# One adaptive-norm layer mixing GLA and RWKV heads, then convolutional FFN

A Trainium2 kernel in Tile, and a series of changes to it. Each change is traced through the code, then its result is given.

The kernel works on 2048 tokens as four blocks of 512, and on the mixers as 16 units of 128 tokens. The generator `stage_b` projects a block into the DRAM tiles `pd`, and `fill` advances it in pieces between other work. For each unit `rwkv_p`, `rwkv_i` and `rwkv_j` build the RWKV matrices and a triangular inverse, `rwkv_s` runs the RWKV state, `gla` runs one gated-linear-attention chunk, and the results go to `mixd`. `stage_d` multiplies `mixd` by `w_out` with weights and activations split into `hi` and `lo` parts, and a second phase runs the convolutional feed-forward network and the final norm. No semaphore is written by hand: the scheduler orders engines and DMAs from the reads and writes of each tile, and the tag slots bound how far work can run ahead.

## The inputs

The reference program's inputs, by name, type and shape:

~~~text
x: float32 [1, 2048, 1024]
c: float32 [1, 1024]
ada_w: float32 [1, 1024, 6144]
ada_b: float32 [1, 6144]
norm_mix_g: float32 [1, 1024]
w_in: float32 [1, 1024, 3344]
w_in_vres: float32 [0, 1024, 32]
gla_gk_up: float32 [1, 16, 256]
gla_gk_b: float32 [1, 256]
gla_norm_g: float32 [1, 128]
rwkv_mu: float32 [1, 1792]
rwkv_mu_vres: float32 [0, 32]
w_lora_up: float32 [1, 64, 512]
w0: float32 [1, 512]
a_lora_up: float32 [1, 64, 512]
a0: float32 [1, 512]
g_lora_up: float32 [1, 128, 512]
v_lora_up: float32 [0, 32, 512]
v0: float32 [0, 512]
k_k: float32 [1, 512]
k_a: float32 [1, 512]
r_k: float32 [1, 8, 64]
gn_g: float32 [1, 512]
gn_b: float32 [1, 512]
w_out: float32 [1, 1024, 1024]
norm_ffn_g: float32 [1, 1024]
ffn_up: float32 [1, 1024, 5632]
ffn_conv_w: float32 [1, 3, 5632]
ffn_conv_b: float32 [1, 5632]
ffn_down: float32 [1, 2816, 1024]
final_g: float32 [1024]
~~~

## The kernel

This version passes the check below. Parts that the changes do not touch are left out, as marked.

~~~python
from contextlib import ExitStack
import numpy as np
import concourse.bass as bass
import concourse.tile as tile
from concourse import mybir
from concourse._compat import with_exitstack
F32 = mybir.dt.float32
F32R = mybir.dt.float32r
BF16 = mybir.dt.bfloat16
U32 = mybir.dt.uint32
AF = mybir.ActivationFunctionType
ALU = mybir.AluOpType
P = 128
D = 1024
KT = 8
NB = 512
CQ = 128
NC_ = 2
NH = 22
DFF = 2816
EPS = 1e-6
GN_EPS = 64e-5
DECAY = float(np.exp(-0.5))
TQ, TK, TV, TG, TZ, TR, TRK, TRV, TWA, TPG = 0, 2, 4, 8, 12, 13, 17, 21, 25, 26
NPROJ = 27
_CL = {}
# ... lines 27 to 31 left out
NCST = _off
def constants():
    c = np.zeros((P, NCST), np.float32)
    def put(name, a):
        o, w = _CL[name]
        a = np.asarray(a, np.float32).reshape(a.shape[0], -1)
        assert a.shape[1] == w
        c[:a.shape[0], o:o + w] = a
# ... lines 40 to 67 left out
    w.append(t <= p)
    put("wlev", np.stack(w, 1))
    return c
_VL = {}
_off = 0
# ... lines 73 to 77 left out
NVEC = _off
@with_exitstack
def hybrid_kernel(ctx, tc, x, cst, vec, c_row, ada_t, w_in, w_z, gk_up, wa_up, g_up,
                  w_out, ffn_up, ffn_down, out, T=2048):
    nc = tc.nc
    NBLK = T // NB
    V = nc.vector
    A = nc.scalar
    G = nc.gpsimd
    PE = nc.tensor
    const = ctx.enter_context(tc.tile_pool(name="const", bufs=1))
    dram = ctx.enter_context(tc.tile_pool(name="dram", bufs=1, space=bass.MemoryType.DRAM))
    ph1 = ExitStack()
    pools = {"psum": ph1.enter_context(tc.tile_pool(name="psum1", bufs=2, space=bass.MemoryType.PSUM)), "g": 2}
    def transpose(out, in_):
        PE.transpose(out=out, in_=in_, identity=ident)
    def gbank():
        return pools["psum"].tile([P, 512], F32, name="g_bank", tag="g", bufs=pools["g"])
    def bank(tag):
        return pools["psum"].tile([P, 512], F32, name=tag + "_bank", tag=tag, bufs=2)
    vt = const.tile([P, NVEC], F32, name="vt")
    nc.sync.dma_start(out=vt, in_=vec)
    def vcol(name, k=0, n=1):
        o, w = _VL[name]
        return vt[:, o + k:o + k + n]
    c0 = _CL["wlev"][0]
    ct = const.tile([P, c0], F32, name="ct")
    nc.sync.dma_start(out=ct, in_=cst[:, 0:c0])
    def cc(name):
        o, w = _CL[name]
        return ct[:, o:o + w]
    ident = cc("ident")
    mhalf = const.tile([P, 8], F32, name="mhalf")
    V.memset(mhalf, -0.5)
    proj = [[None] * NPROJ for _ in range(NBLK)]
    groups = ((TQ, 2), (TK, 2), (TV, 4), (TG, 4), (TZ, 1), (TR, 4), (TRK, 4), (TRV, 4), (TWA, 1), (TPG, 1))
    pd = [{t0: dram.tile([P, n, NB], F32, name=f"proj_{b}_{t0}") for t0, n in groups} for b in range(NBLK)]
    mixd = [dram.tile([P, 8, NB], F32, name=f"mix_{b}") for b in range(NBLK)]
    x2d = [dram.tile([P, KT, NB], F32, name=f"x2_{b}") for b in range(NBLK)]
    mod = const.tile([P, 48], F32, name="mod")
    rn2 = const.tile([P, NBLK, 4], F32, name="rn2")
    ones1 = const.tile([P, 1], F32, name="ones1")
    V.memset(ones1, 1.0)
    pools["w"] = ph1.enter_context(tc.tile_pool(name="wp1", bufs=2))
    pools["np"], pools["nst"], pools["nhl"], pools["nev"] = 2, 5, 3, 2
    pools["h"] = ph1.enter_context(tc.tile_pool(name="hp1", bufs=1))
    split_n = [0]
    class Weights:
        def __init__(self, src, split=True, cols=1024):
            n = pools["np"]
            step = 1024 // n
            self.step = step
            self.st, self.hi, self.lo = [], [], []
            for i in range((cols + step - 1) // step):
                w = min(step, cols - i * step)
                t = pools["w"].tile([P, step], F32, name="w_st", tag="wst", bufs=pools["nst"])
                nc.sync.dma_start(out=t[:, 0:w], in_=src[:, i * step:i * step + w])
                self.st.append(t)
                if split:
                    hi = pools["w"].tile([P, step], F32R, name="w_hi", tag="whi", bufs=pools["nhl"])
                    lo = pools["w"].tile([P, step], F32R, name="w_lo", tag="wlo", bufs=pools["nhl"])
                    A.copy(out=hi[:, 0:w], in_=t[:, 0:w])
                    split_n[0] += 1
                    eng = G if split_n[0] % 3 == 0 else V
                    eng.tensor_tensor(out=lo[:, 0:w], in0=t[:, 0:w], in1=hi[:, 0:w].bitcast(F32), op=ALU.subtract)
                    self.hi.append(hi)
                    self.lo.append(lo)
        def cut(self, which, a, n):
            i = a // self.step
            return which[i][:, a - i * self.step:a - i * self.step + n]
        def pair(self, a, n):
            return self.cut(self.hi, a, n), self.cut(self.lo, a, n)
    stage_tags = (("rw_bk", 1), ("rw_rbk", 2), ("rw_t", 2), ("gl_vg", 1), ("rw_rbk", 2), ("rw_t", 2), ("gl_kl", 1), ("gl_d", 1))
    acc2 = const.tile([P, 96], F32, name="ada_acc")
    def ada_dots(f0, f1, first):
        for ft in range(f0, f1):
            if first:
                tag, nb_ = stage_tags[ft % len(stage_tags)]
                w = cp.tile([P, D], F32, name="ada_st", tag=tag, bufs=nb_)
                nc.sync.dma_start(out=w, in_=ada_t[ft])
                ws = [w[:, 0:NB], w[:, NB:D]]
            else:
                ws = Weights(ada_t[ft], split=False).st
            for i in range(2):
# ... lines 162 to 167 left out
    def finish_mod(at, gname):
        V.scalar_tensor_tensor(out=mod[:, at:at + 8], in0=mod[:, at:at + 8], scalar=1.0, in1=vcol(gname, 0, 8), op0=ALU.add, op1=ALU.mult)
    def rstd_tok(r, sums):
        ps = gbank()
        for t in range(4):
            PE.matmul(out=ps[:, t:t + 1], lhsT=sums[:, t * P:(t + 1) * P], rhs=ones1, start=True, stop=True)
        V.tensor_scalar(out=r, in0=ps[:, 0:4], scalar1=1.0 / D, scalar2=EPS, op0=ALU.mult, op1=ALU.add)
        G.tensor_tensor(out=r, in0=r, in1=mhalf[:, 0:4], op=ALU.pow)
    def spread(np_, r):
        ps = gbank()
        for t in range(4):
            PE.matmul(out=ps[:, t * P:(t + 1) * P], lhsT=r[:, t:t + 1].broadcast_to([P, P]), rhs=ident, start=True, stop=True)
        rb = np_.tile([P, NB], F32, name="rbc", tag="ns", bufs=1)
        A.copy(out=rb, in_=ps)
        return rb
    def add_square(np_, acc, src, first, eng):
        if first:
            A.activation(out=acc, in_=src, func=AF.Square)
        else:
            sq = np_.tile([P, NB], F32, name="x_sq", tag="sq", bufs=1)
            A.activation(out=sq, in_=src, func=AF.Square)
            eng.tensor_tensor(out=acc, in0=acc, in1=sq, op=ALU.add)
    def modulate(np_, src, r, at, hi, lo):
        rb = spread(np_, r)
        for k in range(KT):
            xk = np_.tile([P, NB], F32, name="x_k", tag="xt", bufs=2)
            nc.sync.dma_start(out=xk, in_=src(k))
            V.scalar_tensor_tensor(out=xk, in0=xk, scalar=mod[:, at + 8 + k:at + 9 + k], in1=rb, op0=ALU.mult, op1=ALU.mult)
            A.activation(out=hi[:, k, :], in_=xk, func=AF.Identity, bias=mod[:, at + k:at + k + 1])
            V.scalar_tensor_tensor(out=lo[:, k, :], in0=xk, scalar=mod[:, at + k:at + k + 1], in1=hi[:, k, :].bitcast(F32), op0=ALU.add, op1=ALU.subtract)
    def gemm3(ps, w, hi, lo):
        for k in range(KT):
            wh, wl = w.pair(k * P, P)
            PE.matmul(out=ps, lhsT=wh, rhs=hi[:, k, :], start=k == 0, stop=False)
            PE.matmul(out=ps, lhsT=wh, rhs=lo[:, k, :], start=False, stop=False)
            PE.matmul(out=ps, lhsT=wl, rhs=hi[:, k, :], start=False, stop=k == KT - 1)
    ap = ph1.enter_context(tc.tile_pool(name="ap", bufs=2))
    carry = const.tile([P, 14], F32, name="carry")
    G.memset(carry, 0.0)
    omu = const.tile([P, 14], F32, name="omu")
    V.tensor_scalar(out=omu, in0=vcol("mu", 0, 14), scalar1=-1.0, scalar2=1.0, op0=ALU.mult, op1=ALU.add)
    def dst_of(b, t):
        for t0, n in groups:
            if t0 <= t < t0 + n:
                return pd[b][t0][:, t - t0, :]
    def htiles():
        hi = pools["h"].tile([P, KT, NB], F32R, name="h_hi", tag="hhi")
        lo = pools["h"].tile([P, KT, NB], F32R, name="h_lo", tag="hlo")
        return hi, lo
    def stats_a(b):
        src = lambda k: x[k, :, b * NB:(b + 1) * NB]
        acc = ap.tile([P, NB], F32, name="x_ss", tag="ns", bufs=1)
        for k in range(KT):
            xk = ap.tile([P, NB], F32, name="x_k", tag="xt", bufs=2)
            nc.sync.dma_start(out=xk, in_=src(k))
            add_square(ap, acc, xk, k == 0, G)
        r = const.tile([P, 4], F32, name=f"rn1_{b}")
        rstd_tok(r, acc)
        return r
    def stage_a(b, r=None):
        src = lambda k: x[k, :, b * NB:(b + 1) * NB]
        if r is None:
            r = stats_a(b)
        hi, lo = htiles()
        modulate(ap, src, r, 0, hi, lo)
        return hi, lo
    def stage_b(b, r=None):
# ... lines 235 to 237 left out
        for t in order:
            if t == TZ:
# ... lines 240 to 247 left out
                ev = ap.tile([P, NB], F32, name="ev", tag="ev", bufs=pools["nev"])
# ... lines 249 to 254 left out
            ev = ap.tile([P, NB], F32, name="ev", tag="ev", bufs=pools["nev"])
            if t < TZ:
                    A.activation(out=ev, in_=ps, func=AF.Copy, scale=0.125 if t < TK else 1.0)
            else:
                m = t - TR
                sh = ap.tile([P, NB + 1], F32, name="sh", tag="sh")
# ... lines 261 to 265 left out
            yield
    filler = [None]
    def fill(n=1):
        for _ in range(n):
            if filler[0] is not None and next(filler[0], "end") == "end":
                filler[0] = None
    def stage_d(b):
        hi, lo = htiles()
        for k in range(KT):
            m = ap.tile([P, NB], F32, name="mx", tag="ev", bufs=pools["nev"])
            nc.sync.dma_start(out=m, in_=mixd[b][:, k, :])
            A.copy(out=hi[:, k, :], in_=m)
            V.tensor_tensor(out=lo[:, k, :], in0=m, in1=hi[:, k, :].bitcast(F32), op=ALU.subtract)
        acc = ap.tile([P, NB], F32, name="x_ss", tag="ns", bufs=1)
        for ft in range(KT):
            ps = gbank()
            gemm3(ps, Weights(w_out[ft]), hi, lo)
            xr = ap.tile([P, NB], F32, name="xr", tag="xt", bufs=2)
# ... lines 284 to 289 left out
    cp = ph1.enter_context(tc.tile_pool(name="cp", bufs=1))
    def cst1(shape, name, src=None, dt=F32):
        t = cp.tile(shape, dt, name=name)
        if src is not None:
            nc.sync.dma_start(out=t, in_=src)
        return t
    wa_up = cst1([P, 512], "wa_up", wa_up)
    g_up_sb = cst1([P, 512], "g_up_sb", g_up)
    gk_up_sb = cst1([P, 256], "gk_up_sb", gk_up)
    wlev = cst1([P, 1152], "wlev", dt=F32R)
    for i_ in range(3):
        wtmp = ap.tile([P, 384], F32, name="wtmp", tag="ev", bufs=pools["nev"])
        nc.sync.dma_start(out=wtmp, in_=cst[:, c0 + i_ * 384:c0 + (i_ + 1) * 384])
        A.copy(out=wlev[:, i_ * 384:(i_ + 1) * 384], in_=wtmp)
    w0h = cst1([P, 4], "w0h")
    V.tensor_scalar(out=w0h, in0=vcol("w0", 0, 4), scalar1=0.5, scalar2=None, op0=ALU.mult)
    a0h = cst1([P, 4], "a0h")
    V.tensor_scalar(out=a0h, in0=vcol("a0", 0, 4), scalar1=0.5, scalar2=None, op0=ALU.mult)
    kah = cst1([P, 8], "kah")
    V.tensor_scalar(out=kah[:, 0:4], in0=vcol("k_a", 0, 4), scalar1=0.5, scalar2=None, op0=ALU.mult)
    V.tensor_scalar(out=kah[:, 4:8], in0=vcol("k_a", 0, 4), scalar1=-0.5, scalar2=1.0, op0=ALU.mult, op1=ALU.add)
    gng_h = cst1([P, 1], "gng_h")
    V.tensor_scalar(out=gng_h, in0=vcol("gla_norm_g"), scalar1=0.5, scalar2=None, op0=ALU.mult)
    yfs = [cst1([P, NC_, 4, 64], f"yf{i}") for i in range(2)]
    p1s = cst1([P, 2, 4, 64], "p1s")
    qz = cst1([P, 2, 2, P], "qz")
    atf = cst1([P, 4, P], "atf")
    for t_ in yfs + [p1s, qz, atf]:
        G.memset(t_, 0.0)
    strict_b = cc("strict").unsqueeze(1)
    incl_b = cc("incl").unsqueeze(1)
    inv_m = cc("inv").bitcast(U32).unsqueeze(1).broadcast_to([P, 8, 32])
    ind = cc("ind").rearrange("p (j h) -> p j h", j=4)
    glam = cc("glam").rearrange("p (l i) -> p l i", l=7)
    glam_u = cc("glam").bitcast(U32).rearrange("p (l i) -> p l i", l=7)
    pars = (slice(0, 64), slice(64, 128))
    state = {}
    def gla(b, ch):
        cs = slice(ch * P, (ch + 1) * P)
        qk = cp.tile([P, 2, 2, P], F32, name="gl_qk", tag="gl_qk", bufs=1)
        nc.sync.dma_start(out=qk[:, 0], in_=pd[b][TQ][:, :, cs])
        nc.sync.dma_start(out=qk[:, 1], in_=pd[b][TK][:, :, cs])
        vg = cp.tile([P, 2, 4, P], F32, name="gl_vg", tag="gl_vg", bufs=1)
        nc.sync.dma_start(out=vg[:, 0], in_=pd[b][TV][:, :, cs])
        nc.sync.dma_start(out=vg[:, 1], in_=pd[b][TG][:, :, cs])
        z = cp.tile([P, P], F32, name="gl_z", tag="gl_z", bufs=1)
        nc.sync.dma_start(out=z, in_=pd[b][TZ][:, 0, cs])
        ps = bank("gl")
        PE.matmul(out=ps[:, 0:256], lhsT=z, rhs=gk_up_sb, start=True, stop=True)
        ga = cp.tile([P, 256], F32, name="gl_ga", tag="gl_ga")
        A.activation(out=ga, in_=ps[:, 0:256], func=AF.Abs)
# ... lines 341 to 343 left out
        gh = cp.tile([P, 2, 256], F32R, name="gl_gh", tag="gl_gh")
        A.copy(out=gh[:, 0], in_=ga)
        V.tensor_tensor(out=gh[:, 1], in0=ga, in1=gh[:, 0].bitcast(F32), op=ALU.subtract)
        fill()
# ... lines 348 to 350 left out
        vtk = cp.tile([P, 4, P], F32, name="gl_vt", tag="gl_vt")
        A.copy(out=vtk, in_=vps.rearrange("p (h d) -> p h d", h=4))
        dec = cp.tile([P, 2], F32, name="gl_dec", tag="gl_dec")
        ktk = cp.tile([P, 256], F32, name="gl_kt", tag="gl_kt")
        for f in range(2):
            d = cp.tile([P, 9, P], F32, name="gl_d", tag="gl_d", bufs=1)
# ... lines 357 to 362 left out
            kl = cp.tile([P, 8, P], F32, name="gl_kl", tag="gl_kl", bufs=1)
# ... lines 364 to 366 left out
            for par in range(2):
                r = slice(par * 64, par * 64 + 64)
                V.tensor_tensor(out=qz[r, f, par], in0=d[r, 8], in1=qk[r, 0, f], op=ALU.mult)
            V.tensor_copy(out=dec[:, f:f + 1], in_=d[:, 8, P - 1:P])
            kps = bank("gl")
            transpose(kps[:, 0:P], kl[:, 0, :])
            A.copy(out=ktk[:, f * P:(f + 1) * P], in_=kps[:, 0:P])
            for par in range(2):
                r = slice(par * 64, par * 64 + 64)
                atd = cp.tile([P, 64], F32, name="gl_atd", tag="gl_atd", bufs=2)
# ... lines 377 to 406 left out
        s_new = cp.tile([P, 2, P], F32, name="gl_s", tag="gl_s", bufs=2)
# ... lines 408 to 413 left out
        osb = cp.tile([P, 4, P], F32, name="gl_o", tag="gl_o")
        osq = cp.tile([P, 4, P], F32, name="gl_oq", tag="gl_oq")
        rn = cp.tile([P, 4], F32, name="gl_rn", tag="gl_rn")
# ... lines 417 to 430 left out
    def qp(name, tag=None):
        return cp.tile([P, 4, CQ], F32, name=name, tag=tag or name, bufs=1)
    def head_norm(sq, tag, pre):
# ... lines 434 to 436 left out
        rk = cp.tile([P, 8], F32, name="hn_rk", tag="hn_rk" + tag, bufs=1)
        pre(rk, ps[:, 0:8])
        G.tensor_tensor(out=rk, in0=rk, in1=mhalf, op=ALU.pow)
        rx = cp.tile([P, 8, 64], F32, name="hn_rx", tag="rw_e" if tag == "rp" else "s_tmp", bufs=1)
# ... lines 441 to 447 left out
    def rwkv_p(b, q, n):
        cs = slice(q * CQ, (q + 1) * CQ)
        K, R = qp("rw_k"), qp("rw_r")
        VV = cp.tile([P, 4, CQ], F32, name="rw_v", tag="rw_v", bufs=2)
        wa = cp.tile([P, CQ], F32, name="rw_wa", tag="rw_wa", bufs=1)
        pg = cp.tile([P, CQ], F32, name="rw_pg", tag="rw_pg", bufs=2)
# ... lines 454 to 478 left out
        for j in range(4):
            A.activation(out=kk[:, j], in_=K[:, j], func=AF.Square, scale=vcol("k_k", j))
        nx = head_norm(kk, "rp", lambda o, i: V.tensor_scalar(out=o, in0=i, scalar1=1e-24, scalar2=None, op0=ALU.max))
        for j in range(4):
            V.scalar_tensor_tensor(out=kk[:, j], in0=K[:, j], scalar=vcol("k_k", j), in1=nx[:, j], op0=ALU.mult, op1=ALU.mult)
        e65 = cp.tile([P, 4, NC_, 65], F32, name="rw_e", tag="rw_e", bufs=1)
        ec = cp.tile([P, 4, NC_], F32, name="rw_ec", tag="rw_ec", bufs=2)
# ... lines 486 to 488 left out
        eiv = lw.rearrange("p j (c t) -> p j c t", t=64)
        V.tensor_copy(out=ec, in_=e65[:, :, :, 64])
        V.tensor_tensor(out=kp_, in0=kp_, in1=K, op=ALU.mult)
        G.tensor_tensor(out=an, in0=an, in1=kk, op=ALU.mult)
# ... lines 493 to 496 left out
        T_ = cp.tile([P, NC_, 4, 3, 64], F32, name="rw_t", tag="rw_t", bufs=2)
        tv = T_.rearrange("p c j s t -> p s j c t")
        bk = cp.tile([P, NC_, 4, P], F32, name="rw_bk", tag="rw_bk", bufs=1)
        bkv = bk.rearrange("p c j t -> p j c t")
        V.tensor_tensor(out=tv[:, 2], in0=rc, in1=e65[:, :, :, 1:65], op=ALU.mult)
        for par in range(2):
            r = slice(par * 64, par * 64 + 64)
            b0, k0 = (0, 64) if par == 0 else (64, 0)
            V.tensor_tensor(out=bkv[r, :, :, k0:k0 + 64], in0=kpc[r], in1=eiv[r], op=ALU.mult)
            V.tensor_tensor(out=tv[r, par], in0=kkc[r], in1=e65[r, :, :, 0:64], op=ALU.mult)
            V.tensor_tensor(out=bkv[r, :, :, b0:b0 + 64], in0=anc[r], in1=eiv[r], op=ALU.mult)
        fill()
        mab = cp.tile([P, NC_, 4, 64], F32, name="rw_mab", tag="rw_mab", bufs=2)
        rbk = cp.tile([P, NC_, 2, 4, 64], F32, name="rw_rbk", tag="rw_rbk", bufs=2)
        sb = strict_b.broadcast_to([P, 4, 64])
        for c in range(NC_):
            pss = [bank("rp") for _ in range(2)]
            pws = [p_.rearrange("p (h s t) -> p h s t", h=4, s=2) for p_ in pss]
            for h in range(4):
                PE.matmul(out=pws[0][:, h], lhsT=bk[0:64, c, h, :], rhs=T_[0:64, c, h, 0:3:2, :], start=True, stop=True)
                PE.matmul(out=pws[1][:, h], lhsT=bk[64:128, c, h, :], rhs=T_[64:128, c, h, 1:3, :], start=True, stop=True)
            for par in range(2):
                rb, rk_ = pars[par], pars[1 - par]
                A.copy(out=mab[rb, c], in_=pws[par][rb, :, 0])
                V.tensor_tensor(out=T_[rk_, c, :, par, :], in0=pws[par][rk_, :, 0], in1=sb[rk_], op=ALU.mult)
                V.tensor_tensor(out=rbk[:, c, par], in0=pws[par][:, :, 1], in1=incl_b.broadcast_to([P, 4, 64]), op=ALU.mult)
        mv = mab.rearrange("p c h t -> p (c h) t")
        md = dram.tile([2, 8, 4 * 1040], F32, name="inv_a", tag="inv_a", bufs=2)
        ln = cp.tile([64, 16, 16], F32, name="rw_ln", tag="rw_ln", bufs=1)
        for par in range(2):
            nc.sync.dma_start(out=md[par, :, 0:4096].rearrange("a (p t) -> p a t", t=64), in_=mv[pars[par]])
        for par in range(2):
            nc.sync.dma_start(out=ln[par * 32:par * 32 + 32],
                              in_=md[par].rearrange("a (b y) -> (a b) y", b=4)[:, 0:1024].rearrange("l (s t) -> l s t", t=64)[:, :, 0:16])
        fill()
        rr = qp("rw_rr", "rw_k")
        for j in range(4):
            V.scalar_tensor_tensor(out=rr[:, j], in0=R[:, j], scalar=vcol("r_k", j), in1=kp_[:, j], op0=ALU.mult, op1=ALU.mult)
        bv = cp.tile([P, 4, CQ], F32, name="rw_bv", tag="rw_bv", bufs=2)
        ps = bank("rp")
        pv = ps.rearrange("p (j t) -> p j t", j=4)
        for j in range(4):
            PE.matmul(out=pv[:, j, :], lhsT=cc("bones"), rhs=rr[:, j, :], start=True, stop=True)
        V.tensor_tensor(out=bv, in0=pv, in1=VV, op=ALU.mult)
        bkts = []
        for c in range(NC_):
            ps = bank("rp")
            pv = ps.rearrange("p (h x) -> p h x", h=4)
            for h in range(4):
                transpose(pv[:, h, :], bk[:, c, h, :])
            bkt = cp.tile([P, 4, 2, 64], F32, name="rw_bkt", tag="rw_bkt", bufs=4)
            A.copy(out=bkt.rearrange("p h par d -> p h (par d)"), in_=pv)
            bkts.append(bkt)
        return dict(ln=ln, mv=mv, T=T_, rbk=rbk, bkts=bkts, VV=VV, bv=bv, pg=pg, ec=ec)
    def rwkv_i(p):
        ln = p["ln"]
        yl = cp.tile([64, 16, 16], F32, name="rw_yl", tag="rw_yl", bufs=1)
        pr = cp.tile([64, 16, 16], F32, name="rw_pr", tag="rw_pr", bufs=1)
        G.memset(yl, 0.0)
        G.memset(yl.rearrange("p a b -> p (a b)")[:, 0:256:17], 1.0)
        for t in range(1, 16):
            V.tensor_tensor(out=pr[:, 0:t, 0:t], in0=yl[:, 0:t, 0:t], in1=ln[:, 0:t, t].unsqueeze(1).broadcast_to([64, t, t]), op=ALU.mult)
            V.tensor_reduce(out=yl[:, 0:t, t:t + 1], in_=pr[:, 0:t, 0:t], axis=mybir.AxisListType.X, op=ALU.add)
        yld = dram.tile([2, 8, 4, 16, 16], F32, name="inv_y", tag="inv_y", bufs=2)
        y16 = cp.tile([P, 8, 16], F32, name="rw_y16", tag="rw_y16", bufs=1)
        nc.sync.dma_start(out=yld.rearrange("p a b j c -> (p a b) j c"), in_=yl)
        for par in range(2):
            nc.sync.dma_start(out=y16[pars[par]], in_=yld[par].rearrange("a b j c -> (b j) a c"))
        p["y16"] = y16
    def rwkv_j(p, n):
        y16, mv = p["y16"], p["mv"]
        x32 = cp.tile([P, 8, 32], F32, name="rw_x32", tag="rw_x32", bufs=2)
        z32 = cp.tile([P, 8, 32], F32, name="rw_z32", tag="rw_z32", bufs=1)
        flat = lambda t: t.rearrange("p a b -> p (a b)")
        for i in range(2):
            V.tensor_scalar(out=z32[:, :, 16 * i:16 * i + 16], in0=y16, scalar1=cc("half")[:, i:i + 1], scalar2=None, op0=ALU.mult)
        V.transpose(out=flat(x32), in_=flat(z32))
        ps = bank("rs")
        pv = ps.rearrange("p (a t) -> p a t", t=32)
        for a_ in range(8):
            for i in range(4):
                r = slice(32 * i, 32 * i + 32)
                PE.matmul(out=pv[r, a_, :], lhsT=mv[r, a_, 32 * (i % 2):32 * (i % 2) + 32], rhs=x32[r, a_, :], start=True, stop=True)
        qm = cp.tile([P, 8, 32], F32, name="rw_qm", tag="rw_x32", bufs=2)
        A.copy(out=qm, in_=pv[:, 0:8])
        ps = bank("rs")
        pv = ps.rearrange("p (a t) -> p a t", t=32)
        for a_ in range(8):
            for i in range(4):
                r = slice(32 * i, 32 * i + 32)
                PE.matmul(out=pv[r, a_, :], lhsT=qm[r, a_, :], rhs=z32[r, a_, :], start=True, stop=True)
        V.copy_predicated(out=z32, mask=inv_m, data=pv[:, 0:8])
        V.transpose(out=flat(x32), in_=flat(z32))
        yf = yfs[n % 2]
        yfv = yf.rearrange("p c h t -> p (c h) t")
        for i in range(4):
            rr_ = slice(32 * i, 32 * i + 32)
            cb = (i % 2) * 32
            (A.copy if i % 2 else V.tensor_copy)(out=yfv[rr_, :, cb:cb + 32], in_=z32[rr_])
        ps = bank("rs")
        pv = ps.rearrange("p (a t) -> p a t", t=32)
        for a_ in range(8):
            for par in range(2):
                r0, r1 = par * 64, par * 64 + 32
                PE.matmul(out=pv[r1:r1 + 32, a_, :], lhsT=mv[r0:r0 + 32, a_, 32:64], rhs=x32[r0:r0 + 32, a_, :], start=True, stop=True)
        qb = cp.tile([P, 8, 32], F32, name="rw_qb", tag="rw_x32", bufs=2)
        for par in range(2):
            r1 = slice(par * 64 + 32, par * 64 + 64)
            (A.copy if par else V.tensor_copy)(out=qb[r1], in_=pv[r1, 0:8])
        ps = bank("rs")
        pv = ps.rearrange("p (a t) -> p a t", t=32)
        for a_ in range(8):
            for par in range(2):
                r0, r1 = par * 64, par * 64 + 32
                PE.matmul(out=pv[r0:r0 + 32, a_, :], lhsT=qb[r1:r1 + 32, a_, :], rhs=z32[r1:r1 + 32, a_, :], start=True, stop=True)
        for par in range(2):
            r0 = slice(par * 64, par * 64 + 32)
            (A.copy if par else V.tensor_copy)(out=yfv[r0, :, 32:64], in_=pv[r0, 0:8])
        p["yf"] = yf
    def rwkv_s(b, q, parts):
        T_, rbk, yf, bkts, VV, bv, pg, ec = (parts[k_] for k_ in ("T", "rbk", "yf", "bkts", "VV", "bv", "pg", "ec"))
        cs = slice(q * CQ, (q + 1) * CQ)
        yq = cp.tile([P, 4, CQ], F32, name="rw_yq", tag="rw_yq", bufs=1)
        for c in range(NC_):
            if "sv" in state:
                sv = state["sv"]
            else:
                sv = cp.tile([P, 2, 4, 64], F32, name="rw_sv", tag="rw_sv", bufs=2)
                G.memset(sv[0:64, 0], 0.0)
                G.memset(sv[64:128, 1], 0.0)
            uv = cp.tile([P, 2, 4, 64], F32, name="rw_uv", tag="rw_uv", bufs=2)
            ps = bank("rs")
            pv = ps.rearrange("p (h d) -> p h d", h=8)
            for h in range(4):
                vs = VV[:, h, c * 64:(c + 1) * 64]
                PE.matmul(out=pv[64:128, h, :], lhsT=vs, rhs=cc("cen")[:, 0:64], start=True, stop=True)
                PE.matmul(out=pv[0:64, h, :], lhsT=vs, rhs=cc("cen")[:, 64:128], start=True, stop=True)
            A.copy(out=sv[64:128, 0], in_=pv[64:128, 0:4])
            A.copy(out=sv[0:64, 1], in_=pv[0:64, 0:4])
            A.copy(out=uv[64:128, 0], in_=pv[64:128, 0:4])
            A.copy(out=uv[0:64, 1], in_=pv[0:64, 0:4])
            ps = bank("rs")
            pv = ps.rearrange("p (h d) -> p h d", h=8)
            for h in range(4):
                for par in range(2):
                    PE.matmul(out=pv[par * 64:par * 64 + 64, h, :], lhsT=T_[:, c, h, par, :], rhs=sv[:, par, h, :], start=True, stop=True)
            for par in range(2):
                r = slice(par * 64, par * 64 + 64)
                A.copy(out=p1s[r, par], in_=pv[r, 0:4])
            ps = bank("rs")
            pv = ps.rearrange("p (h d) -> p h d", h=8)
            for h in range(4):
                for par in range(2):
                    PE.matmul(out=pv[par * 64:par * 64 + 64, h, :], lhsT=yf[:, c, h, :], rhs=p1s[:, par, h, :], start=True, stop=True)
            for par in range(2):
                r = slice(par * 64, par * 64 + 64)
                A.copy(out=uv[r, par], in_=pv[r, 0:4])
            fill()
            ps = bank("rs")
# ... lines 656 to 659 left out
            svn = cp.tile([P, 2, 4, 64], F32, name="rw_sv", tag="rw_sv", bufs=2)
# ... lines 661 to 671 left out
            for h in range(4):
                for par in range(2):
                    r = slice(par * 64, par * 64 + 64)
                    PE.matmul(out=pv[r, h, :], lhsT=uv[:, par, h, :], rhs=rbk[:, c, par, h, :], start=False, stop=h == 3)
            A.copy(out=yq[:, :, c * 64:(c + 1) * 64], in_=pv[:, 0:4])
        ysq = cp.tile([P, 4, CQ], F32, name="rw_ysq", tag="s_tmp", bufs=1)
        A.activation(out=ysq, in_=yq, func=AF.Square)
        nx = head_norm(ysq, "rs", lambda o, i: V.tensor_scalar(out=o, in0=i, scalar1=1.0 / 64.0, scalar2=GN_EPS, op0=ALU.mult, op1=ALU.add))
        for j in range(4):
            V.scalar_tensor_tensor(out=yq[:, j], in0=yq[:, j], scalar=vcol("gn_g", j), in1=nx[:, j], op0=ALU.mult, op1=ALU.mult)
            V.scalar_tensor_tensor(out=yq[:, j], in0=yq[:, j], scalar=vcol("gn_b", j), in1=bv[:, j], op0=ALU.add, op1=ALU.add)
        A.activation(out=pg, in_=pg, func=AF.Tanh, scale=0.5)
        G.tensor_scalar(out=pg, in0=pg, scalar1=0.5, scalar2=0.5, op0=ALU.mult, op1=ALU.add)
        ps = bank("rs")
        pv = ps.rearrange("p (j t) -> p j t", j=4)
        for j in range(4):
            PE.matmul(out=pv[:, j, :], lhsT=g_up_sb[:, j * P:(j + 1) * P], rhs=pg, start=True, stop=True)
        V.tensor_tensor(out=yq, in0=pv, in1=yq, op=ALU.mult)
        nc.sync.dma_start(out=mixd[b][:, 4:8, cs], in_=yq)
    scr = ap.tile([P, D], F32, name="sc_row", tag="scr", bufs=1)
    nc.sync.dma_start(out=scr, in_=c_row.broadcast_to([P, D]))
    for i in range(2):
        tm = ap.tile([P, NB], F32, name="sc_th", tag="sq", bufs=1)
        sv_ = scr[:, i * NB:(i + 1) * NB]
        A.activation(out=tm, in_=sv_, func=AF.Tanh, scale=0.5)
        V.scalar_tensor_tensor(out=sv_, in0=tm, scalar=1.0, in1=sv_, op0=ALU.add, op1=ALU.mult)
    V.tensor_scalar(out=scr, in0=scr, scalar1=0.5, scalar2=None, op0=ALU.mult)
    r0 = stats_a(0)
    for _ in ada_dots(0, 16, True):
        pass
    finish_mod(8, "norm_mix_g")
    filler[0] = stage_b(0, r0)
    fill(100)
    units = [(b, q) for b in range(NBLK) for q in range(4)]
    nu = len(units)
    parts = {}
    def ada_rest():
        yield from ada_dots(16, 48, False)
        finish_mod(32, "norm_ffn_g")
    rest = ada_rest()
    def spare():
        for b in range(NBLK - 1):
            yield from stage_d(b)
    def prepare(n):
        if n % 4 == 0 and n > 0:
            fill(100)
        if n % 4 == 0:
            nb = n // 4 + 1
            filler[0] = stage_b(nb) if nb < NBLK else spare()
        parts[n] = rwkv_p(*units[n], n)
        rwkv_i(parts[n])
        for _ in range(2):
            next(rest, None)
    prepare(0)
    rwkv_j(parts[0], 0)
    prepare(1)
    for n, (b, q) in enumerate(units):
        rwkv_s(b, q, parts.pop(n))
        if n + 1 < nu:
            rwkv_j(parts[n + 1], n + 1)
        if n + 2 < nu:
            if n + 2 == nu - 4:
                for _ in rest:
                    pass
            prepare(n + 2)
        gla(b, q)
    fill(100)
    ph1.close()
    pools["psum"] = ctx.enter_context(tc.tile_pool(name="psum2", bufs=8, space=bass.MemoryType.PSUM, reuse_waits="tile"))
    pools["g"] = 8
    pools["w"] = ctx.enter_context(tc.tile_pool(name="wp2", bufs=2, reuse_waits="tile"))
    pools["np"], pools["nst"], pools["nhl"], pools["nev"] = 1, 2, 3, 2
    pools["h"] = ctx.enter_context(tc.tile_pool(name="hp2", bufs=2, reuse_waits="tile"))
    ep = ctx.enter_context(tc.tile_pool(name="ep", bufs=2, reuse_waits="tile"))
# ... lines 746 to 748 left out
    ccar = ep.tile([P, 2 * NH, 2], F32, name="ccar", bufs=1)
    G.memset(ccar, 0.0)
    HB = 2
    o_cw, _ = _VL["conv_w"]
    def conv_tile(t, hs):
        w = Weights(ffn_up[t])
        cvs = []
        for hi, lo in hs:
            ps = gbank()
            gemm3(ps, w, hi, lo)
            ub = ep.tile([P, NB + 2], F32, name="ub", tag="ub")
            G.tensor_copy(out=ub[:, 0:2], in_=ccar[:, t])
            A.copy(out=ub[:, 2:NB + 2], in_=ps)
            cv = ep.tile([P, NB], F32, name="cv", tag="cv", bufs=4)
            A.activation(out=cv, in_=ps, func=AF.Identity, scale=vt[:, o_cw + 88 + t:o_cw + 89 + t], bias=vcol("conv_b", t))
# ... lines 764 to 766 left out
            cvs.append(cv)
        return cvs
    def stage_h(b):
        hi, lo = htiles()
        modulate(ep, lambda k: x2d[b][:, k, :], rn2[:, b], 24, hi, lo)
        return hi, lo
    kgroups = ((0, 5), (5, 10), (10, 14), (14, 18), (18, 22))
    def stage_e(e, hs):
        bs_ = range(e * HB, (e + 1) * HB)
        acc = [[ep.tile([P, NB], F32, name="acc", tag="acc", bufs=8 * HB) for _ in range(KT)] for _ in bs_]
        sums = [ep.tile([P, NB], F32, name="x_ss", tag="fs", bufs=HB) for _ in bs_]
        nxt = []
        for k0, k1 in kgroups:
            hid = []
            for j in range(k0, k1):
# ... lines 782 to 784 left out
                for cg, cv in zip(cgs, cvs):
                    th = ep.tile([P, NB], F32, name="th", tag="th")
# ... lines 787 to 789 left out
                    hh = ep.tile([P, NB], F32R, name="hh", tag="hh", bufs=5 * HB)
                    hl = ep.tile([P, NB], F32R, name="hl", tag="hl", bufs=5 * HB)
# ... lines 792 to 814 left out
        for i, b in enumerate(bs_):
            r = ep.tile([P, 4], F32, name="rn3", tag="rn3", bufs=2)
# ... lines 817 to 826 left out
def layout(inputs):
    f = lambda n: np.asarray(inputs[n])
    ca = np.ascontiguousarray
    def fm(v):
        return np.asarray(v).reshape(-1, P).T
    def col_tiles(w):
        k, n = w.shape
        return ca(w.reshape(k // P, P, n // P, P).transpose(2, 1, 0, 3).reshape(n // P, P, k))
    ada_w, ada_b = f("ada_w")[0], f("ada_b")[0]
    w_in = f("w_in")[0]
    cw = f("ffn_conv_w")[0]
    mu = f("rwkv_mu")[0]
    vec = np.zeros((P, NVEC), np.float32)
    def put(n, a):
        o, w = _VL[n]
        assert a.shape == (P, w), (n, a.shape)
        vec[:, o:o + w] = a
    put("ada_b", fm(ada_b))
    put("norm_mix_g", fm(f("norm_mix_g")[0]))
    put("norm_ffn_g", fm(f("norm_ffn_g")[0]))
    put("gla_norm_g", fm(f("gla_norm_g")[0]))
    put("mu", fm(mu))
    for n in ("w0", "a0", "k_k", "k_a", "gn_g", "gn_b"):
        put(n, fm(f(n)[0]))
    put("r_k", fm(f("r_k")[0].reshape(-1)))
    put("conv_w", np.concatenate([fm(cw[j]) for j in range(3)], 1))
    put("conv_b", fm(f("ffn_conv_b")[0]))
    put("final_g", fm(f("final_g")))
    put("zone", (np.arange(P) == 16)[:, None])
    wz = np.zeros((KT, P, 32), np.float32)
    wz[:, :, 0:16] = w_in[:, 1536:1552].reshape(KT, P, 16)
    gk = np.zeros((4, 32, 256), np.float32)
    gk[:, 0:16] = f("gla_gk_up")[0]
    gk[0, 16] = f("gla_gk_b")[0]
    return {
        "x": ca(f("x")[0].T.reshape(KT, P, -1)),
        "cst": constants(),
        "vec": vec,
        "c_row": ca(f("c")[0:1]),
        "ada_t": ca(ada_w.T.reshape(48, P, D)),
        "w_in": col_tiles(np.concatenate([w_in[:, 0:1536], w_in[:, 1552:]], 1)),
        "w_z": ca(wz.transpose(1, 0, 2).reshape(P, KT * 32)),
        "gk_up": gk.reshape(P, 256),
        "wa_up": np.concatenate([f("w_lora_up")[0], f("a_lora_up")[0]], 0),
        "g_up": ca(f("g_lora_up")[0]),
        "w_out": col_tiles(f("w_out")[0]),
        "ffn_up": col_tiles(f("ffn_up")[0]),
        "ffn_down": col_tiles(f("ffn_down")[0]),
    }
def kernel(**inputs):
    import concourse.bacc as bacc
    from concourse.bass_utils import run_bass_kernel_spmd
    nc = bacc.Bacc("TRN2", target_bir_lowering=False, num_devices=1)
    arrays = layout(inputs)
    args = {n: nc.dram_tensor("in_" + n, a.shape, mybir.dt.from_np(a.dtype), kind="ExternalInput").ap() for n, a in arrays.items()}
    out = nc.dram_tensor("out_0", (KT, P, 2048), F32, kind="ExternalOutput").ap()
    with tile.TileContext(nc) as tc:
        hybrid_kernel(tc, out=out, **args)
    r = run_bass_kernel_spmd(nc, [{"in_" + n: a for n, a in arrays.items()}], core_ids=[0])
    return np.ascontiguousarray(r.results[0]["out_0"].reshape(D, 2048).T).reshape(1, 2048, D)
~~~

## The check

Each version is built for the chip and then run in the instruction-level simulator with its race detector on. The run must end, and the outputs must be finite and agree with the reference within bounds. A version can fail by a data race (a PSUM bank conflict among them), a semaphore race, a deadlock, NaN or inf, wrong values, a read of memory that it has not written, or a refusal by the build. The simulator fills memory that was never written with NaN and refuses most reads of bytes that still belong to an earlier tile. Tile gives a tile its slot at its first write; tiles of one tag take their slots in the order in which the code first writes them, while other ready work may be reordered; a deadlock over slots is found when the kernel is built.

## Change 1, to the kernel above

~~~diff
--- before.py
+++ after.py
@@ -734,7 +734,7 @@
                 for _ in rest:
                     pass
             prepare(n + 2)
-        gla(b, q)
+            gla(*units[n + 2])
     fill(100)
     ph1.close()
     pools["psum"] = ctx.enter_context(tc.tile_pool(name="psum2", bufs=8, space=bass.MemoryType.PSUM, reuse_waits="tile"))
@@ -880,7 +880,7 @@
     arrays = layout(inputs)
     args = {n: nc.dram_tensor("in_" + n, a.shape, mybir.dt.from_np(a.dtype), kind="ExternalInput").ap() for n, a in arrays.items()}
     out = nc.dram_tensor("out_0", (KT, P, 2048), F32, kind="ExternalOutput").ap()
-    with tile.TileContext(nc) as tc:
+    with tile.TileContext(nc, schedule_with_timeline_sim=True) as tc:
         hybrid_kernel(tc, out=out, **args)
     r = run_bass_kernel_spmd(nc, [{"in_" + n: a for n, a in arrays.items()}], core_ids=[0])
     return np.ascontiguousarray(r.results[0]["out_0"].reshape(D, 2048).T).reshape(1, 2048, D)
~~~

The change moves the `gla` call into the `if n + 2 < nu` branch, applies it to `units[n + 2]`, and builds under `schedule_with_timeline_sim=True`. Two things are to be checked: whether `prepare(n + 2)` leaves the `pd` tiles of that unit written before `gla` reads them, and whether every unit gets one `gla` call, so that all of `mixd` is written before `stage_d` loads it.

`prepare(n + 2)` calls `fill(100)` when `n + 2` is 4, 8 or 12. `stage_b` yields per projection and `NPROJ` is 27, so the block's `pd` tiles are complete before `rwkv_p`; block 0 is finished by the `fill(100)` ahead of `prepare(0)`. `gla(*units[n + 2])` stands after that, and the new scheduling option cannot reverse a read-after-write dependency. The first place holds.

`nu` is 16, so the branch is taken for n = 0 to 13 and `gla` gets units 2 to 15: 14 calls. Units 0 and 1 are columns 0 to 255 of block 0. `rwkv_s` covers them but writes only `mixd[b][:, 4:8, cs]`; planes 0 to 3 are `gla`'s share and stay unwritten there.

`spare`, installed by `prepare(12)`, starts `stage_d(0)`. Its first load is `mixd[b][:, k, :]` with k = 0, and 256 of the 512 columns are NaN on all 128 partitions. A second fault, GLA starting at unit 2 without the history of 256 tokens, would show only in values compared after the run.

Verdict: it produces NaN or inf.

Result: the version produced NaN or inf.

~~~text
NonfiniteError: mix_0_109 has 32768 nan elements, 50%
~~~

## Change 2, to the kernel above

~~~diff
--- before.py
+++ after.py
@@ -725,6 +725,8 @@
     prepare(0)
     rwkv_j(parts[0], 0)
     prepare(1)
+    gla(*units[0])
+    gla(*units[1])
     for n, (b, q) in enumerate(units):
         rwkv_s(b, q, parts.pop(n))
         if n + 1 < nu:
@@ -734,7 +736,7 @@
                 for _ in rest:
                     pass
             prepare(n + 2)
-        gla(b, q)
+            gla(*units[n + 2])
     fill(100)
     ph1.close()
     pools["psum"] = ctx.enter_context(tc.tile_pool(name="psum2", bufs=8, space=bass.MemoryType.PSUM, reuse_waits="tile"))
@@ -880,7 +882,7 @@
     arrays = layout(inputs)
     args = {n: nc.dram_tensor("in_" + n, a.shape, mybir.dt.from_np(a.dtype), kind="ExternalInput").ap() for n, a in arrays.items()}
     out = nc.dram_tensor("out_0", (KT, P, 2048), F32, kind="ExternalOutput").ap()
-    with tile.TileContext(nc) as tc:
+    with tile.TileContext(nc, schedule_with_timeline_sim=True) as tc:
         hybrid_kernel(tc, out=out, **args)
     r = run_bass_kernel_spmd(nc, [{"in_" + n: a for n, a in arrays.items()}], core_ids=[0])
     return np.ascontiguousarray(r.results[0]["out_0"].reshape(D, 2048).T).reshape(1, 2048, D)
~~~

The change runs `gla` for the first two units before the loop, then for `units[n + 2]` after each `prepare(n + 2)`, and schedules with `schedule_with_timeline_sim=True`. Two things are to be checked: whether `gla` visits each unit exactly once and in order, with its `pd` tiles already written, and whether each `stage_d` reads `mixd` only after both `gla` and `rwkv_s` have written that block.

The added lines run units 0 and 1, and the branch `n + 2 < nu`, with `nu` 16, runs units 2 to 15 for n = 0 to 13. That is 16 calls in ascending order, one per unit. Block 0's `pd` tiles are finished by the `fill(100)` ahead of `prepare(0)`. For units 4, 8 and 12, `prepare` calls `fill(100)` first, and `stage_b` with its 27 projections runs out before `gla` reads the block. The first place holds, since the timeline option cannot reverse these data dependencies.

`spare` is installed by `prepare(12)` at n = 10 and visits blocks 0, 1 and 2. By then `gla` has run through unit 11 and `rwkv_s` through unit 10, so blocks 0 and 1 are complete. Block 2 lacks only `rwkv_s` for unit 11. Between the installation and that write stand one `rwkv_p`, one `gla` and one `rwkv_s`. The kernel above has the same calls there, so `stage_d(2)` comes no earlier against that write. Block 3 is outside `range(NBLK - 1)`. The second place holds.

Verdict: it passes the check.

Result: the version passed the check.

## Change 3, to the kernel above

~~~diff
--- before.py
+++ after.py
@@ -880,7 +880,7 @@
     arrays = layout(inputs)
     args = {n: nc.dram_tensor("in_" + n, a.shape, mybir.dt.from_np(a.dtype), kind="ExternalInput").ap() for n, a in arrays.items()}
     out = nc.dram_tensor("out_0", (KT, P, 2048), F32, kind="ExternalOutput").ap()
-    with tile.TileContext(nc) as tc:
+    with tile.TileContext(nc, schedule_with_timeline_sim=True) as tc:
         hybrid_kernel(tc, out=out, **args)
     r = run_bass_kernel_spmd(nc, [{"in_" + n: a for n, a in arrays.items()}], core_ids=[0])
     return np.ascontiguousarray(r.results[0]["out_0"].reshape(D, 2048).T).reshape(1, 2048, D)
~~~

The change passes `schedule_with_timeline_sim=True` to `TileContext` and leaves the kernel body as it was. Two things are to be checked: whether first writes to tags with few slots, such as `rw_x32` and `wst`, can still all be placed without a cycle of waits, and whether accumulation groups that share a PSUM bank, as in `rwkv_s`, keep their start and accumulate order under any schedule the dependencies allow.

`rw_x32` has two slots, and `rwkv_j` first writes `x32`, `qm` and `qb` in that order. `qm` is last read by the second matmul group and `x32` by the third; both stand before the copies that write `qb`. The next unit's `x32` follows a finished `rwkv_j`. `wst` has five slots, and a split tile is last read by the `eng.tensor_tensor` of its own iteration, while `ada_dots` holds two unsplit tiles. Each first write waits on reads that stand earlier in the code, so no circle closes whichever ready work goes first.

In `rwkv_s` each `bank("rs")` is one 2 KiB bank, and the last group adds with `start=False, stop=h == 3`. Accesses to one bank of one tile are kept in code order. The Trainium skill's page "TensorE: Matmul & The Clock Gate" states that matmuls start and complete in program order. The starting matmul therefore stays ahead of the adds, and the `A.copy` into `yq` behind them. Tags `g`, `gl`, `rp` and `rs` take two banks each, eight in all. Both places hold.

Verdict: it passes the check.

Result: the version passed the check.
